# A change to a kernel

A Trainium2 kernel in raw Bass. Each change is traced through the code before it is run; then its result is given, and at the end why.

## The inputs

From the reference program:

~~~python
D_MODEL = 2048
BATCH = 1
SEQ = 256
DEPTH = 1
GRID_W = 64
CTX_LEN = 256
F32 = jnp.float32
HY_WIDTH = D_MODEL
HY_ORDER = 2
HY_SHORT = 3
HY_BANDS = 16
HY_EMB = 2 * HY_BANDS + 1
HY_FFN = 64
HY_MIN_DECAY = math.log(1e-2) / 1.5
HY_MAX_DECAY = math.log(1e-2) / 0.3
SSD_INNER = 2 * D_MODEL
SSD_HEAD_DIM = 64
SSD_HEADS = SSD_INNER // SSD_HEAD_DIM
SSD_STATE = 128
SSD_GROUPS = 8
SSD_HPG = SSD_HEADS // SSD_GROUPS
SSD_CONV = 3
SSD_CHUNK = 128
SSD_CONV_DIM = SSD_INNER + 2 * SSD_GROUPS * SSD_STATE
OFF_X = HY_ORDER * HY_WIDTH + HY_WIDTH
OFF_B = OFF_X + SSD_INNER
OFF_C = OFF_B + SSD_GROUPS * SSD_STATE
OFF_DT = OFF_C + SSD_GROUPS * SSD_STATE
OFF_Z = OFF_DT + 2 * SSD_HEADS
OFF_GATE = OFF_Z + SSD_INNER
N_COLS = OFF_GATE + 2 * D_MODEL
PEER_HEADS = 8
PEER_NKEYS = 128
PEER_EXPERTS = PEER_NKEYS * PEER_NKEYS
PEER_TOPK = 16
PEER_DKEY = 256
PEER_BLOCK = 128
DEEPNORM_ALPHA = (2.0 * DEPTH) ** 0.25
DEEPNORM_BETA = (8.0 * DEPTH) ** -0.25
~~~

The reference program's inputs, by name, type and shape:

~~~text
x: float32 [1, 256, 2048]
c: float32 [1, 2048]
ctx: float32 [1, 256, 2048]
c_ctx: float32 [2048]
ada_w: float32 [1, 2048, 12288]
ada_b: float32 [1, 12288]
w_in: float32 [1, 2048, 20608]
hy_conv_w: float32 [1, 3, 6144]
hy_conv_b: float32 [1, 6144]
hy_ffn_w1: float32 [1, 33, 64]
hy_ffn_b1: float32 [1, 64]
hy_freq1: float32 [1, 64]
hy_ffn_w2: float32 [1, 64, 64]
hy_ffn_b2: float32 [1, 64]
hy_freq2: float32 [1, 64]
hy_ffn_w3: float32 [1, 64, 4096]
hy_skip: float32 [1, 2, 2048]
ssd_conv_w: float32 [1, 3, 6144]
ssd_conv_b: float32 [1, 6144]
ssd_a_log: float32 [1, 2, 64]
ssd_dt_bias: float32 [1, 2, 64]
ssd_d: float32 [1, 2, 64]
ssd_norm_w: float32 [1, 4096]
w_branch_hy: float32 [1, 2048, 2048]
w_branch_ssd: float32 [1, 4096, 2048]
w_out: float32 [1, 2048, 2048]
ln1_g: float32 [1, 2048]
ln1_b: float32 [1, 2048]
peer_wq: float32 [1, 2048, 2048]
peer_subkeys: float32 [1, 8, 2, 128, 128]
peer_u: float32 [1, 16384, 2048]
peer_v: float32 [1, 16384, 2048]
ln2_g: float32 [1, 2048]
ln2_b: float32 [1, 2048]
~~~

## The kernel

This version passes the check below. Parts that the changes do not touch are left out, as marked.

~~~python
from contextlib import ExitStack
import numpy as np
import concourse.bass as bass
from concourse import mybir
ALU = mybir.AluOpType
ACT = mybir.ActivationFunctionType
AX = mybir.AxisListType.X
F32 = mybir.dt.float32
U32 = mybir.dt.uint32
P = 128
D = 2048
T = 256
TT = T // P
KT = D // P
# ... lines 15 to 21 left out
HALF = P // 2
CH = 512
NCHUNK = D // CH
ORDER = 2
# ... lines 26 to 28 left out
MOD_TILES = 2 * NCHUNK * RING
# ... lines 30 to 49 left out
        self.sem, self.base, self.k, self.per, self.it = sem, 0, 0, 0, None
# ... lines 51 to 63 left out
def span(lo, n):
    return slice(lo, lo + n) if isinstance(lo, int) else bass.ds(lo, n)
# ... lines 66 to 89 left out
def block_a(nc, m, d):
    with ExitStack() as ctx:
# ... lines 92 to 94 left out
        def sem(name):
            handle = ctx.enter_context(nc.semaphore(name))
            m.spent.append(handle.num)
            return handle
        ps = m.ps
        F0, ABS, ADA, DFT, MISC = 0, 2, 3, 4, 7
        cvec = sb("cvec", [P, KT, 2])
        xin = sb("xin", [P, 2 * TT, D])
        stats = sb("stats", [P, 2 * TT, 4, 6])
        mv = sb("mv", [P, 2 * TT, 2])
        x_var = sb("x_var", [P, 2 * TT])
        x_rstd = sb("x_rstd", [P, 2 * TT])
# ... lines 107 to 116 left out
        w3 = sb("w3", [P, NCHUNK, ORDER, CH])
        window = sb("window", [P, NCHUNK, TT, CH])
        skip = sb("skip", [1, ORDER * D])
        sel2 = sb("sel2", [P, 2])
        hw = sb("hw", [P, 3, TT, CH])
        habs = sb("habs", [P, TT, CH])
        habs_sum = sb("habs_sum", [P, CH])
        hinv = sb("hinv", [P, CH])
        hdiff = sb("hw_difference", [P, 2, CH])
        hf = sb("hf", [P, 3, CH])
        ada_rows = sb("ada_rows", [P, CH])
        wdt = sb("wdt", [P, KT, P])
        first = sem("first_small_loaded")
        small = sem("small_loaded")
# ... lines 131 to 137 stand in the diff
        ff_arg = sem("ffn_arguments")
        ff_sin = sem("ffn_sines")
        ada_a = sem("ada_rows_copied")
        ada_pe = sem("ada_rows_turned")
        mod_c = sem("modulation_columns")
        f3_mm = sem("filter_rows_projected")
        f_win = sem("filter_windowed")
        f_abs = sem("filter_abs")
        f_half = sem("filter_abs_halves_added")
        f_sum = sem("filter_abs_summed")
        f_eps = sem("filter_sums_read")
        f_norm = sem("filter_normalised")
        f_diff = sem("filter_halves_subtracted")
        f_dft = sem("filter_transformed")
        f_out = sem("filter_copied")
        f_stored = sem("filter_stored")
        st = sem("dve_step")
        x_varied = sem("variances")
        x_std = sem("standard_deviations")
        x_normed = sem("x_normalised")
        x_tr = sem("x_transposed")
        mod_v = sem("late_tiles_modulated_by_dve")
        mod_a = sem("tiles_modulated_by_act")
# ... lines 161 to 167 stand in the diff
            @block.sync
            def _(sp):
                def filter_piece(n):
                    for half in range(2):
                        sp.dma_start(w3[half * 64:(half + 1) * 64, n], d.hy_w3[n]).then_inc(piece_in[n], 16)
                    sp.dma_start(window[:, n], d.window[n]).then_inc(piece_in[n], 16)
                for dst, src in ((feats, d.feats), (w1, d.hy_w1), (w2, d.hy_w2), (ffp, d.hy_ffp), (cvec, d.cvec)):
                    sp.dma_start(dst[:], src).then_inc(first, 16)
                for s in range(RING):
                    sp.dma_start(m.ring[:, s, :], d.w_mod[s]).then_inc(m.w_full[s], 16)
                filter_piece(0)
                sp.dma_start(xin[:, 0:TT, :], d.x).then_inc(x_loaded[0], 16)
                for dst, src in ((m.adab, d.adab), (skip, d.hy_skip), (sel2, d.sel2)):
                    sp.dma_start(dst[:], src).then_inc(small, 16)
                sp.dma_start(dftf[:], d.dft_fwd).then_inc(dft_in, 16)
                sp.dma_start(xin[:, TT:2 * TT, :], d.ctx).then_inc(x_loaded[1], 16)
                for s in range(1, SLOTS):
# ... lines 185 to 193 stand in the diff
            @block.gpsimd
            def _(pool):
                nc.gpsimd.memset(m.csil[:], 0.0).then_inc(consts, 1)
                nc.gpsimd.memset(m.ones[:], 1.0).then_inc(consts, 1)
                pool.wait_ge(consts, 2)
                for dst, op, sign in ((m.ident, ALU.is_equal, 1), (m.mask_f, ALU.is_ge, -1), (m.mask_b, ALU.is_ge, 1)):
# ... lines 200 to 205 stand in the diff
                    nc.gpsimd.tensor_tensor(habs_sum[:], habs[:, 0, :], habs[:, 1, :], ALU.add).then_inc(f_half, 1)
            @block.scalar
            def _(act):
# ... lines 209 to 221 stand in the diff
                        act.wait_ge(ada_pe, s)
                    nc.scalar.copy(ada_rows[:], ps[:, ADA, :]).then_inc(ada_a, 1)
                def absolute(s):
                    act.wait_ge(f_win, TT * s + TT)
                    if s:
                        act.wait_ge(f_half, s)
                    nc.scalar.activation(habs[:], hw[:, s % 3], ACT.Abs).then_inc(f_abs, 1)
                def modulate(k):
                    act.wait_ge(x_tr, k + 1)
                    act.wait_ge(mod_c, 2 * (k // 4) + 2)
                    for s in range(2):
                        nc.scalar.activation(m.mT[:, k, s * T:(s + 1) * T], ps[:, bank_of(k), s * T:(s + 1) * T], ACT.Identity,
                                             bias=m.modc[:, k, s:s + 1], scale=m.modc[:, KT + k, s:s + 1]).then_inc(mod_a, 1)
                act.wait_ge(first, 80)
                act.wait_ge(consts, 1)
                nc.scalar.activation(m.csil[:, :, 0:2], cvec[:], ACT.Silu).then_inc(csilu, 1)
# ... lines 238 to 263 stand in the diff
                def sine_argument(n, src, bias, freq):
                    arg, k = harg[0:n, :], hk[0:n, :]
                    t = c.inc(nc.vector.tensor_scalar(arg, src, bias, freq, ALU.add, ALU.mult))
                    v.wait_ge(st, t)
                    t = c.inc(nc.vector.tensor_scalar(k, arg, 1.0 / (2 * np.pi), SIN_MAGIC, ALU.mult, ALU.add))
                    v.wait_ge(st, t)
                    t = c.inc(nc.vector.tensor_scalar(k, k, -SIN_MAGIC, None, ALU.add))
                    for part in TWO_PI_PARTS:
                        v.wait_ge(st, t)
                        t = c.inc(nc.vector.scalar_tensor_tensor(arg, k, -part, arg, ALU.mult, ALU.add))
                    v.wait_ge(st, t)
                    nc.vector.tensor_scalar(arg, arg, 3.1415925, -3.1415925, ALU.min, ALU.max).then_inc(ff_arg, 1)
                def normalise_x(n):
                    rows = range(TT * n, TT * n + TT)
                    of = slice(TT * n, TT * n + TT)
                    v.wait_ge(x_loaded[n], 16)
                    for t in rows:
                        for q in range(4):
                            k = c.inc(nc.vector.bn_stats(stats[:, t, q, :], xin[:, t, q * 512:(q + 1) * 512]))
                    v.wait_ge(st, k)
                    for t in rows:
                        k = c.inc(nc.vector.bn_aggr(mv[:, t, :], stats[:, t]))
                    v.wait_ge(st, k)
                    nc.vector.tensor_scalar(x_var[:, of], mv[:, of, 1], 1e-6, None, ALU.add).then_inc(x_varied, 1)
                    v.wait_ge(x_std, n + 1)
# ... lines 289 to 294 stand in the diff
                def windowed(s):
                    v.wait_ge(f3_mm, s + 1)
                    if s >= 3:
                        v.wait_ge(f_dft, s - 2)
                    for t in range(TT):
                        nc.vector.tensor_tensor(hw[:, s % 3, t, :], ps[:, F0 + t, :], window[:, s // 2, t, :], ALU.mult).then_inc(f_win, 1)
# ... lines 301 to 307 stand in the diff
                    h = hw[:, s % 3]
                    v.wait_ge(f_sum, s + 1)
                    nc.vector.tensor_scalar(hinv[:], ps[:, ABS, :], 1e-6, None, ALU.add).then_inc(f_eps, 1)
                    v.wait_ge(f_eps, s + 1)
                    n = c.inc(nc.vector.reciprocal(hinv[:], hinv[:]))
                    v.wait_ge(st, n)
                    n = c.inc(nc.vector.tensor_tensor(h, h, hinv[:].unsqueeze(1).to_broadcast([P, TT, CH]), ALU.mult))
                    v.wait_ge(st, n)
                    row = hw[0:1, s % 3, 1, :]
                    nc.vector.tensor_tensor(row, row, skip[:, s // 2 * CH + s % 2 * D:s // 2 * CH + s % 2 * D + CH],
                                            ALU.add).then_inc(f_norm, 1)
                    v.wait_ge(f_norm, s + 1)
                    if s >= 2:
                        v.wait_ge(f_dft, s - 1)
                    nc.vector.tensor_tensor(hdiff[:, s % 2, :], hw[:, s % 3, 0, :], hw[:, s % 3, 1, :], ALU.subtract).then_inc(f_diff, 1)
                def modulate(k):
                    v.wait_ge(x_tr, k + 1)
                    for s in range(2):
                        nc.vector.tensor_scalar(m.mT[:, k, s * T:(s + 1) * T], ps[:, bank_of(k), s * T:(s + 1) * T],
                                                m.modc[:, KT + k, s:s + 1], m.modc[:, k, s:s + 1],
                                                ALU.mult, ALU.add).then_inc(mod_v, 1)
                v.wait_ge(first, 80)
                v.wait_ge(ff_mm, 1)
                sine_argument(64, ps[0:64, MISC, 0:T], ffp[0:64, 0:1], ffp[0:64, 1:2])
# ... lines 332 to 352 stand in the diff
                    pe.wait_ge(f_half, s + 1)
                    if s:
                        pe.wait_ge(f_eps, s)
# ... lines 356 to 365 stand in the diff
                    if s % 2 == 0:
# ... lines 367 to 381 stand in the diff
                            mm = nc.tensor.matmul(ps[32 * g:32 * g + 32, ADA, :], m.csil[:, 4 * kk + g, :],
                                                  m.ring[:, slot, g * CH:(g + 1) * CH], start=(kk == 0), stop=(kk == RING - 1))
                        mm.then_inc(m.w_used, 1)
                def transpose(k):
                    for t in range(2 * TT):
                        mm = nc.tensor.transpose(ps[:, bank_of(k), t * P:(t + 1) * P], xin[:, t, k * P:(k + 1) * P], m.ident[:])
                    mm.then_inc(x_tr, 1)
                def transform(s):
                    pe.wait_ge(f_norm, s + 1)
                    if s:
                        pe.wait_ge(f_out, s)
                    for b in range(2):
                        for t in range(TT):
                            nc.tensor.matmul(ps[:, DFT + b, :], dftf[:, 2 * b + t, :], hw[:, s % 3, t, :],
                                             start=(t == 0), stop=(t == TT - 1))
                    pe.wait_ge(f_diff, s + 1)
# ... lines 398 to 403 stand in the diff
                nc.tensor.matmul(ps[0:64, MISC, 0:T], w1[:], feats[:], start=True, stop=True).then_inc(ff_mm, 1)
                pe.wait_ge(ff_sin, 1)
# ... lines 406 to 445 stand in the diff
            return ctx.enter_context(nc.sbuf_tensor(name, shape, dt))
        def sem(name):
            return ctx.enter_context(nc.semaphore(name))
        ps = m.ps
        NCONV = 2 + XTILES + 6
        taps = sb("taps", [P, GROUPS, NCONV, 4])
        norm_w = sb("norm_w", [P, GROUPS, XTILES])
        dskip2 = sb("dskip2", [P, 2, GROUPS, XTILES])
        dskip = sb("dskip", [P, GROUPS, XTILES])
        tap = sb("tap_g", [P, NCONV, 4])
        nw = sb("nw_g", [P, XTILES])
        dsk = sb("dsk_g", [P, XTILES])
# ... lines 458 to 477 left out
        wend, after, ones_t = (chain[:, T * n:T * n + T] for n in range(12, 15))
# ... lines 479 to 492 left out
        small = sem("b_small_loaded")
# ... lines 494 to 532 left out
        with nc.Block() as block:
            @block.sync
            def _(sp):
                sp.sem_clear(range(min(m.spent), max(m.spent) + 1))
                sp.dma_start(dtp[:], d.dtp).then_inc(dtp_in, 16)
                sp.dma_start(taps[:], d.taps).then_inc(small, 16)
                sp.dma_start(norm_w[:], d.norm_w).then_inc(small, 16)
                sp.dma_start(dskip2[:], d.ssd_d).then_inc(small, 16)
# ... lines 541 to 584 left out
            def _(act):
# ... lines 586 to 589 left out
                def silu(g, ci):
# ... lines 591 to 594 left out
                    elif ci == 0:
# ... lines 596 to 617 left out
                def group(g, head):
# ... lines 619 to 643 left out
                    for t in range(TT):
                        dia = slice(t * P, (t + 1) * P)
                        nc.scalar.activation(w[:, :, t, dia], w[:, :, t, dia], ACT.Exp).then_inc(off_a, 1)
                    act.wait_ge(off_a, 3 * g + 3)
                    for r in range(2):
                        first, second = slice(r * P, r * P + P), slice((1 - r) * P, (1 - r) * P + P)
# ... lines 650 to 673 left out
                    nc.scalar.activation(rstd[:], var[:], ACT.Sqrt).then_inc(sd_a, 1)
# ... lines 675 to 683 left out
            def _(v):
# ... lines 685 to 693 left out
                def ada_products(g, n, head):
                    for b in range(2):
                        v.wait_ge(ada_in[b], 64 * g + 8 * n + 16)
                        for j in range(ADA_K):
                            k = ADA_K * (n + b) + j
                            if k:
                                v.wait_ge(ada_used, 16 * g + k)
                                nc.vector.scalar_tensor_tensor(adas[:], adat[:, b, j, :], m.csil[:, k, 0:1], adas[:],
                                                               ALU.mult, ALU.add).then_inc(ada_used, 1)
                            else:
                                if not head:
                                    v.wait_ge(ada_pe, g)
                                nc.vector.tensor_scalar(adas[:], adat[:, b, j, :], m.csil[:, k, 0:1], None, ALU.mult).then_inc(ada_used, 1)
# ... lines 707 to 732 left out
                fwd, bwd = slice(0, 64), slice(64, P)
# ... lines 734 to 757 left out
                v.wait_ge(small, 48)
                n = c.inc(nc.vector.tensor_tensor(dskip[:], dskip2[:, 0], dskip2[:, 1], ALU.add))
                v.wait_ge(st, n)
                def group(g, head):
# ... lines 762 to 767 left out
                    for ci in range(2 + XTILES):
                        s = 1 if ci == 1 else 2
                        side_taps(g, ci, ci, conv[:, ci % 2, 0:s * T].rearrange("p (s t) -> p s t", t=T), s)
                        if ci >= 2:
                            ada_products(g, 2 * (ci - 2), head)
# ... lines 773 to 796 left out
                    for t in range(TT):
                        dia = slice(t * P, (t + 1) * P)
                        for h in range(HPG):
                            n = c.inc(nc.vector.tensor_scalar(w[:, h, t, dia], rows[:, 0, h, dia], cu[:, t, 0, h:h + 1],
                                                              None, ALU.subtract))
                    v.wait_ge(st, n)
                    for t in range(TT):
                        dia = slice(t * P, (t + 1) * P)
                        for h in range(HPG):
                            last = nc.vector.scalar_tensor_tensor(w[:, h, t, dia], rows[:, 1, h, dia], cu[:, t, 1, h:h + 1],
                                                                  w[:, h, t, dia], ALU.subtract, ALU.min)
# ... lines 808 to 820 left out
                    for t in range(TT):
                        dia = slice(t * P, (t + 1) * P)
# ... lines 823 to 827 left out
                    for t in range(TT):
                        dia = slice(t * P, (t + 1) * P)
# ... lines 830 to 862 left out
            def _(pe):
# ... lines 864 to 888 left out
                def group(g, head):
                    for k in range(GROUP_TILES - 1):
                        if 4 <= k < 10 or k >= 14:
                            pe.wait_ge(conv_v, 24 * g + 2 * (k - 4 if k < 10 else k - 8) + 2)
                        elif k >= 10:
# ... lines 894 to 929 left out
                    for i in range(XTILES):
                        if i >= 2:
                            pe.wait_ge(yg_v, 8 * g + 2 * (i - 2) + 1)
                        for half in range(2):
                            h = 2 * i + half
                            out = ps[half * HEAD:(half + 1) * HEAD, 6 + i % 2, 0:T]
                            of_head = slice(h * HEAD, (h + 1) * HEAD)
# ... lines 937 to 953 left out
def block_c(nc, m, d):
    with ExitStack() as ctx:
        def sb(name, shape, dt=F32):
            return ctx.enter_context(nc.sbuf_tensor(name, shape, dt))
        def sem(name):
            return ctx.enter_context(nc.semaphore(name))
        ps = m.ps
        CT = CH // P
        GC = GATE_TILES // NCHUNK
# ... lines 963 to 965 left out
        hf = sb("hf_c", [P, ORDER, 4, CH])
        vt = sb("vt", [P, TT, CH])
        g1t = sb("g1t", [P, TT, CH])
        zt = sb("zt", [P, TT, CH])
        diff = sb("halves_difference", [P, CH])
        yf = sb("yf", [P, 4, CH])
        pa = sb("pa", [P, 2, CH])
        pb = sb("pb", [P, 2, CH])
        small = sem("c_small_loaded")
        vg_in = sem("v_g1_loaded")
        g2_in = sem("g2_loaded")
        hf_in = [sem("spectrum_1_loaded"), sem("spectrum_2_loaded")]
# ... lines 978 to 980 left out
        dft = sem("spectra_of_input")
        mul = sem("spectra_multiplied")
        yf_p = sem("product_spectra")
        inv_pe = sem("back_in_time")
        z_v = sem("z_gated")
        out_v = sem("hyena_gated")
        gate_a = sem("gates_ready")
        with nc.Block() as block:
            @block.sync
            def _(sp):
                def load_u(kinds, c, s):
                    for g in range(2):
# ... lines 993 to 1002 stand in the diff
                with sp.Fori(0, NCHUNK - 1) as c:
                    for k in range(GC):
                        sp.wait_ge(m.w_used, GC * c + (START_C + k + 1))
                        load_ring(d.w_stream, GC * c + (N_B + RING + k), k % RING)
                        if k == 3:
# ... lines 1008 to 1017 stand in the diff
                for k in range(RING):
                    sp.wait_ge(m.w_used, START_C + N_C - GC + k + 1)
                    load_ring(d.w_stream, N_B + N_C - RING + k, k)
                for k in range(RING):
                    sp.wait_ge(m.w_used, START_C + N_C - RING + k + 1)
                    load_ring(d.w_mix, k, k)
            @block.gpsimd
            def _(pool):
                with pool.Fori(0, NCHUNK) as c:
                    for o in range(ORDER):
                        if o == 0:
# ... lines 1029 to 1034 left out
                        nc.gpsimd.tensor_tensor(diff[:], src[:, 0, :], src[:, 1, :], ALU.subtract).then_inc(diff_p, 1)
# ... lines 1036 to 1040 left out
                        nc.gpsimd.tensor_tensor(yf[:, 0, :], pa[:, 0, :], pa[:, 1, :], ALU.subtract).then_inc(yf_p, 1)
# ... lines 1042 to 1044 left out
            def _(act):
                with act.Fori(0, NCHUNK) as c:
# ... lines 1047 to 1051 left out
                        for t in range(TT):
                            act.wait_ge(tr, 2 * TT * c + TT * n + t + 1)
                            nc.scalar.copy(dst[:, t, :], ps[:, 2 + t, :]).then_inc(tr_a, 1)
                    gates([0, 1])
                    act.wait_ge(dft, 2 * c)
                    copies(0, vt)
                    gates([2])
                    act.wait_ge(z_v, TT * c)
                    copies(1, g1t)
                    gates(range(3, GC))
            @block.vector
            def _(v):
# ... lines 1064 to 1070 stand in the diff
                        nc.vector.tensor_tensor(pb[:], spectrum, hf[:, o, 1::-1, :], ALU.mult).then_inc(mul, 1)
                        if o == 0:
                            v.wait_ge(inv_pe, 4 * c)
                        else:
                            v.wait_ge(inv_pe, 4 * c + 2)
                        nc.vector.tensor_tensor(yf[:, 2:4, :], ps[:, 6, :].unsqueeze(1).to_broadcast([P, 2, CH]), hf[:, o, 2:4, :],
                                                ALU.mult).then_inc(mul, 1)
                        if o == 0:
                            for t in range(TT):
                                v.wait_ge(inv_pe, 4 * c + t + 1)
                                v.wait_ge(tr_a, 2 * TT * c + TT + t + 1)
                                nc.vector.tensor_tensor(zt[:, t, :], g1t[:, t, :], ps[:, 2 + t, :], ALU.mult).then_inc(z_v, 1)
# ... lines 1083 to 1088 left out
            def _(pe):
                with pe.Fori(0, NCHUNK) as c:
# ... lines 1091 to 1105 left out
                    def transform(src, o):
                        for b in range(2):
                            for t in range(TT):
                                nc.tensor.matmul(ps[:, 4 + b, :], fwd[:, 2 * b + t, :], src[:, t, :],
                                                 start=(t == 0), stop=(t == TT - 1))
                        pe.wait_ge(diff_p, 2 * c + o + 1)
                        nc.tensor.matmul(ps[:, 6, :], fwd[:, 4, :], diff[:], start=True, stop=True).then_inc(dft, 1)
                    pe.wait_ge(gate_a, GC * c)
                    gates([0, 1])
                    pe.wait_ge(small, 32)
# ... lines 1116 to 1121 left out
                    transform(vt, 0)
# ... lines 1123 to 1133 left out
                    transform(zt, 1)
# ... lines 1135 to 1147 left out
        def sem(name):
            return ctx.enter_context(nc.semaphore(name))
        ps = m.ps
# ... lines 1151 to 1202 left out
def row_stats(nc, v, c, stats, mv, src, chunk):
# ... lines 1204 to 1207 left out
    return c.inc(nc.vector.bn_aggr(mv, stats[:, 0:n, :]))
def scale_shift(nc, v, c, rows, mean, rstd, g, b):
    for x, mu in zip(rows, mean):
        t = c.inc(nc.vector.scalar_tensor_tensor(x, x, mu, g, ALU.subtract, ALU.mult))
# ... lines 1212 to 1215 left out
def block_e(nc, m, d):
    with ExitStack() as ctx:
        def sb(name, shape, dt=F32):
            return ctx.enter_context(nc.sbuf_tensor(name, shape, dt))
        def sem(name):
            return ctx.enter_context(nc.semaphore(name))
        ps = m.ps
# ... lines 1223 to 1229 left out
        mv = sb("e_mv", [P, TT, 2])
# ... lines 1231 to 1252 left out
        with nc.Block() as block:
# ... lines 1254 to 1263 left out
            def _(act):
                act.wait_ge(var_v, 1)
                nc.scalar.activation(rstd[:], var[:], ACT.Sqrt).then_inc(sd_a, 1)
                act.wait_ge(var_v, 2)
                nc.scalar.activation(rstd[:], var[:], ACT.Sqrt).then_inc(sd_a, 1)
# ... lines 1269 to 1275 left out
                for blk in range(4):
# ... lines 1277 to 1280 left out
                    nc.scalar.activation(qr[:, 4 * blk:4 * blk + 4], qvar[:, 4 * blk:4 * blk + 4], ACT.Sqrt).then_inc(sd_a, 1)
            @block.vector
            def _(v):
# ... lines 1284 to 1288 left out
                for q_ in range(4):
                    cols = slice(512 * q_, 512 * q_ + 512)
                    v.wait_ge(m.w_used, START_OUT + 4 * q_ + 4)
                    for t in range(TT):
                        n = c.inc(nc.vector.tensor_tensor(tmp[:, t, :], gt1[:, cols], ps[:, 2 * (q_ % 2) + t, :], ALU.mult))
                    v.wait_ge(st, n)
                    for t in range(TT):
                        nc.vector.scalar_tensor_tensor(m.h[:, t, cols], m.h[:, t, cols], ALPHA, tmp[:, t, :],
                                                       ALU.mult, ALU.add).then_inc(mix_v, 1)
                    v.wait_ge(mix_v, TT * q_ + TT)
                    for t in range(TT):
                        n = c.inc(nc.vector.bn_stats(stats[:, t, q_, :], m.h[:, t, cols]))
                def deviations(turn, n):
                    v.wait_ge(st, n)
                    for t in range(TT):
                        n = c.inc(nc.vector.bn_aggr(mv[:, t, :], stats[:, t]))
                    v.wait_ge(st, n)
                    nc.vector.tensor_scalar(var[:], mv[:, :, 1], 1e-6, None, ALU.add).then_inc(var_v, 1)
# ... lines 1307 to 1311 left out
                scale_shift(nc, v, c, [m.h[:, t, :] for t in range(TT)], [mv[:, t, 0:1] for t in range(TT)],
# ... lines 1313 to 1317 left out
                for t in range(TT):
                    nc.vector.tensor_scalar(m.h2[:, t, :], m.h[:, t, :], mv[:, t, 0:1], rstd[:, t:t + 1],
                                            ALU.subtract, ALU.mult).then_inc(h2_v, 1)
# ... lines 1321 to 1334 left out
                for blk in range(4):
                    v.wait_ge(q_a, 2 * blk + 2)
                    each = [(4 * blk + 2 * a + t, q[:, t, (2 * blk + a) * 256:(2 * blk + a + 1) * 256]) for a in range(2) for t in range(TT)]
                    of_blk = slice(4 * blk, 4 * blk + 4)
# ... lines 1339 to 1349 left out
                    for i, a in each:
                        nc.vector.tensor_scalar(a, a, qmv[:, i, 0:1], qr[:, i:i + 1], ALU.subtract, ALU.mult).then_inc(q_v, 1)
            @block.tensor
            def _(pe):
                def square(start, of, base_free):
                    with pe.Fori(0, 2) as i:
                        for b in range(2):
                            base_free(i, b)
                            for kq in range(4):
                                slot = await_tile(pe, m, start, 4 * b + kq, 8, i)
                                for kk in range(4):
                                    k = 4 * kq + kk
                                    for t in range(TT):
                                        mm = nc.tensor.matmul(ps[:, 2 * b + t, :], m.mT[:, k, of + t * P:of + (t + 1) * P],
# ... lines 1364 to 1379 left out
def block_f(nc, m, d):
    with ExitStack() as ctx:
        def sb(name, shape, dt=F32):
            return ctx.enter_context(nc.sbuf_tensor(name, shape, dt))
        def sem(name):
            return ctx.enter_context(nc.semaphore(name))
        ps = m.ps
        S = TOPK // 2
# ... lines 1388 to 1419 left out
        mv = sb("f_mv", [P, 2])
# ... lines 1421 to 1423 left out
        small = sem("f_small_loaded")
# ... lines 1425 to 1452 left out
        with nc.Block() as block:
            @block.sync
            def _(sp):
                sp.dma_start(keys.rearrange("p a b -> p (a b)"), d.keys.rearrange("p a b c -> p (a b c)")).then_inc(keys_in, 16)
                sp.dma_start(iota[:], d.iota).then_inc(small, 16)
# ... lines 1458 to 1468 left out
            def _(pool):
                with pool.Fori(0, TT * HP) as i:
                    for h in range(2):
                        pool.wait_ge(idx_v, 2 * i + (h + 1))
                        for slots, table, into, free in ((u_slot, d.peer_u, u_in, u_free), (v_slot, d.peer_v, v_in, v_free)):
                            for n in range(S):
                                pool.wait_ge(free, 2 * S * i + (S * h + n + 1))
                                pool.sem_inc(turns, 1)
# ... lines 1477 to 1484 left out
            def _(act):
# ... lines 1486 to 1513 left out
                for t in range(TT):
                    act.wait_ge(var_v, t + 1)
                    nc.scalar.activation(rstd[:], var[:], ACT.Sqrt).then_inc(sd_a, 1)
            @block.vector
            def _(v):
# ... lines 1519 to 1522 left out
                def select(unit):
# ... lines 1524 to 1556 left out
                    nc.vector.tensor_scalar(arg[:], top[:], top[:, 0:1], None, ALU.subtract).then_inc(arg_v, 1)
# ... lines 1558 to 1584 left out
                v.wait_ge(small, 16)
# ... lines 1586 to 1615 left out
                for t in range(TT):
# ... lines 1617 to 1619 left out
                    for b in range(4):
                        cols = slice(b * 512, (b + 1) * 512)
                        n = c.inc(nc.vector.tensor_tensor(f[:, cols], gt2[:, cols], ps[:, 4 * t + b, :], ALU.mult))
# ... lines 1623 to 1625 left out
                    n = row_stats(nc, v, c, stats, mv[:], h, 512)
                    v.wait_ge(st, n)
                    nc.vector.tensor_scalar(var[:], mv[:, 1:2], 1e-6, None, ALU.add).then_inc(var_v, 1)
# ... lines 1629 to 1632 left out
                    if t == 0:
                        nc.vector.tensor_scalar(h, h, mv[:, 0:1], rstd[:], ALU.subtract, ALU.mult).then_inc(norm_v, 1)
                        v.wait_ge(norm_v, 1)
                v.wait_ge(rows_in[1], 32)
                half = [slice(k * D // 2, (k + 1) * D // 2) for k in range(2)]
                for k in range(2):
                    n = c.inc(nc.vector.scalar_tensor_tensor(h[:, half[k]], h[:, half[k]], mv[:, 0:1], lng[:, half[k]], ALU.subtract, ALU.mult))
# ... lines 1640 to 1643 left out
            def _(pe):
# ... lines 1645 to 1668 left out
                for t in range(TT):
                    for b in range(4):
                        mm = nc.tensor.matmul(ps[:, 4 * t + b, :], zero[:], m.h2[:, t, b * 512:(b + 1) * 512], start=True, stop=False)
                    if t == 0:
                        mm.then_inc(v_free, S)
                    with pe.Fori(0, HP) as i:
                        for h in range(2):
                            for n in range(S):
                                step = 2 * i + (2 * HP * t + h)
                                pe.wait_ge(dia_a, S * step + (n + 1))
                                pe.wait_ge(v_in[n], 16 * step + 16)
                                for b in range(4):
                                    mm = nc.tensor.matmul(ps[:, 4 * t + b, :], dia[:, n, :], v_slot[n][:, b * 512:(b + 1) * 512], start=False, stop=False)
                                mm.then_inc(v_free, 1)
                    for b in range(4):
# ... lines 1684 to 1690 stand in the diff
    "mod_rows": (4 * KT, P),
}
class Args:
    pass
def build(nc, d):
    with ExitStack() as ctx:
        m = Args()
        def sb(name, shape, dt=F32):
            return ctx.enter_context(nc.sbuf_tensor(name, shape, dt))
        m.ps = ctx.enter_context(nc.psum_tensor("ps", [P, 8, 512], F32))
        m.ring = sb("ring", [P, RING, KT * P])
        m.w_full = [ctx.enter_context(nc.semaphore(f"ring_slot_{s}_full")) for s in range(RING)]
# ... lines 1703 to 1730 left out
def shape_constants():
# ... lines 1732 to 1753 left out
    window = np.exp((-dist[:, None] * deltas[None]).astype(np.float64)).reshape(TT, P, NCHUNK, CH).transpose(2, 1, 0, 3)
    return {"dft_fwd": fwd, "dft_inv": inv, "feats": feats, "window": window,
            "iota": np.tile(np.arange(TOPK), (P, 1)), "sel2": np.arange(P)[:, None] % 32 == np.arange(2)[None]}
# ... lines 1757 to 1761 left out
def layouts(i):
    a = {k: np.ascontiguousarray(v) for k, v in i.items()}
    p = {k: v[0] for k, v in a.items() if k not in ("x", "c", "ctx", "c_ctx")}
    hy = (ORDER + 1) * D
# ... lines 1766 to 1780 left out
    def cols(v):
        return np.ascontiguousarray(v.reshape(-1, P).T)
    out = {
# ... lines 1784 to 1786 left out
        "adab": cols(p["ada_b"]),
        "w_stream": np.concatenate(order),
        "w_mod": p["ada_w"][:, :2 * D].reshape(RING, 4, P, 2, NCHUNK, CH).transpose(4, 3, 0, 2, 1, 5).reshape(MOD_TILES, P, 4 * CH),
        "w_ada": p["ada_w"][:, ADA_FIRST * P:].reshape(ADA_TILES, ADA_K, P, GROUPS, ADA_COLS).transpose(3, 0, 2, 1, 4)
                 .reshape(GROUPS * ADA_TILES, P, ADA_K, ADA_COLS),
        "w_dt": win[off_dt].reshape(P, KT, P),
# ... lines 1793 to 1798 left out
        "norm_w": cols(p["ssd_norm_w"]).reshape(P, GROUPS, XTILES),
        "hy_w1": p["hy_ffn_w1"], "hy_w2": np.concatenate([p["hy_ffn_w2"]] * 2, 1),
        "hy_w3": p["hy_ffn_w3"].reshape(64, ORDER, NCHUNK, CH).transpose(2, 0, 1, 3),
# ... lines 1802 to 1824 left out
~~~

## The check

Each version is built for the chip and then run in the instruction-level simulator with its race detector on. The run must end, and the outputs must be finite and agree with the reference within bounds. A version can fail by a data race, a semaphore race, a deadlock, NaN or inf, wrong values, a read of memory that it has not written, or a refusal by the build. The simulator fills memory that was never written with NaN and refuses most reads of bytes that still belong to an earlier tile.

## Change 1, to the kernel above

~~~diff
--- before.py
+++ after.py
@@ -131,7 +131,8 @@
         dft_in = sem("dft_matrix_loaded")
         x_loaded = [sem("x_loaded"), sem("ctx_loaded")]
         piece_in = [sem(f"filter_piece_{n}_loaded") for n in range(NCHUNK)]
-        wdt_loaded = sem("wdt_loaded")
+        wdt_loaded = [sem(f"wdt_part_{n}_loaded") for n in range(3)]
+        x_sd = sem("ctx_deviations_ready")
         consts = sem("consts_made")
         csilu = sem("c_silu_done")
         ff_mm = sem("ffn_products")
@@ -161,7 +162,7 @@
         SLOTS = ORDER * NCHUNK
         LATE = 2 * (SLOTS - 2)
         def bank_of(k):
-            return F0 + k % 2 if k < LATE else (F0, F0 + 1, ADA, F0)[k - LATE]
+            return F0 + k % 2 if k < LATE else (F0, F0 + 1, ABS, F0)[k - LATE]
         def tiles_of(s):
             return range(2 * (s - 2), 2 * s - 2) if 2 <= s < SLOTS else ()
         with nc.Block() as block:
@@ -185,9 +186,11 @@
                     for b in range(RING):
                         sp.wait_ge(m.w_used, RING * (s - 1) + b + 1)
                         sp.dma_start(m.ring[:, b, :], d.w_mod[RING * s + b]).then_inc(m.w_full[b], 16)
-                    if s % 2 and s < SLOTS - 1:
+                    if s % 2 == 0:
+                        sp.dma_start(wdt[:, 5 * (s // 2 - 1):5 * (s // 2 - 1) + 5 + (s == 6), :],
+                                     d.w_dt[:, 5 * (s // 2 - 1):5 * (s // 2 - 1) + 5 + (s == 6), :]).then_inc(wdt_loaded[s // 2 - 1], 16)
+                    elif s < SLOTS - 1:
                         filter_piece((s + 1) // 2)
-                sp.dma_start(wdt[:], d.w_dt).then_inc(wdt_loaded, 16)
                 for b in range(RING):
                     sp.wait_ge(m.w_used, START_B + b - RING + 1)
                     sp.dma_start(m.ring[:, b, :], d.w_stream[b]).then_inc(m.w_full[b], 16)
@@ -200,6 +203,11 @@
                     nc.gpsimd.affine_select(out=dst[:], in_=m.ones[:], compare_op=op, fill=0.0, base=0,
                                             pattern=[[-sign, P]], channel_multiplier=sign).then_inc(consts, 1)
                 for s in range(SLOTS):
+                    if s == 2:
+                        pool.wait_ge(x_sd, 1)
+                        for t in range(TT, 2 * TT):
+                            nc.gpsimd.tensor_scalar(xin[:, t, :], xin[:, t, :], mv[:, t, 0:1], x_rstd[:, t:t + 1],
+                                                    ALU.subtract, ALU.mult).then_inc(x_normed, 1)
                     pool.wait_ge(f_abs, s + 1)
                     if s:
                         pool.wait_ge(f_sum, s)
@@ -209,13 +217,10 @@
                 def copy_spectrum(s):
                     act.wait_ge(f_dft, s + 1)
                     if s:
-                        act.wait_ge(f_stored, 48 * s)
+                        act.wait_ge(f_stored, 16 * s)
                     nc.scalar.copy(hf[:], ps[:, DFT:DFT + 3, :]).then_inc(f_out, 1)
                     act.wait_ge(f_out, s + 1)
-                    spec = d.hf[s]
-                    act.dma_start(spec[:, 0:3 * CH], hf[:].rearrange("p a b -> p (a b)")).then_inc(f_stored, 16)
-                    act.dma_start(spec[0:HALF, 3 * CH:4 * CH], hf[HALF:P, 2, :]).then_inc(f_stored, 16)
-                    act.dma_start(spec[HALF:P, 3 * CH:4 * CH], hf[0:HALF, 2, :]).then_inc(f_stored, 16)
+                    act.dma_start(d.hf[s], hf[:].rearrange("p a b -> p (a b)")).then_inc(f_stored, 16)
                 def copy_ada(s):
                     act.wait_ge(m.w_used, RING * s + RING)
                     if s:
@@ -238,26 +243,28 @@
                 for n, dst in enumerate((h1, h2)):
                     act.wait_ge(ff_arg, n + 1)
                     nc.scalar.activation(dst[:], harg[0:(64, P)[n], :], ACT.Sin).then_inc(ff_sin, 1)
-                for s in range(SLOTS):
-                    if s >= 3:
-                        copy_spectrum(s - 3)
-                    if s == 0:
-                        copy_ada(s)
-                    absolute(s)
-                    if s < 2:
-                        act.wait_ge(x_varied, s + 1)
-                        of = slice(TT * s, TT * s + TT)
-                        nc.scalar.activation(x_rstd[:, of], x_var[:, of], ACT.Sqrt).then_inc(x_std, 1)
-                    if s:
-                        copy_ada(s)
+                def x_deviation(n):
+                    act.wait_ge(x_varied, n + 1)
+                    of = slice(TT * n, TT * n + TT)
+                    nc.scalar.activation(x_rstd[:, of], x_var[:, of], ACT.Sqrt).then_inc(x_std, 1)
+                copy_ada(0)
+                absolute(0)
+                x_deviation(0)
+                absolute(1)
+                x_deviation(1)
+                for s in range(1, SLOTS):
+                    if s >= 2:
+                        copy_spectrum(s - 2)
+                    if s < SLOTS - 1:
+                        absolute(s + 1)
+                    copy_ada(s)
                     for k in tiles_of(s):
                         modulate(k)
-                copy_spectrum(SLOTS - 3)
+                copy_spectrum(SLOTS - 2)
                 modulate(LATE + 1)
-                copy_spectrum(SLOTS - 2)
+                copy_spectrum(SLOTS - 1)
                 modulate(LATE + 3)
-                copy_spectrum(SLOTS - 1)
-                act.wait_ge(f_stored, 48 * SLOTS)
+                act.wait_ge(f_stored, 16 * SLOTS)
             @block.vector
             def _(v):
                 c = Count(st)
@@ -289,6 +296,9 @@
                     k = c.inc(nc.vector.reciprocal(x_rstd[:, of], x_rstd[:, of]))
                     v.wait_ge(st, k)
                     newton_rsqrt(nc, v, c, x_rstd[:, of], x_var[:, of], x_tmp[:, of])
+                    if n:
+                        v.sem_inc(x_sd, 1)
+                        return
                     for t in rows:
                         nc.vector.tensor_scalar(xin[:, t, :], xin[:, t, :], mv[:, t, 0:1], x_rstd[:, t:t + 1],
                                                 ALU.subtract, ALU.mult).then_inc(x_normed, 1)
@@ -301,7 +311,7 @@
                 def modulation(s):
                     lo = KT * (s % 2) + 4 * (s // 2)
                     v.wait_ge(ada_pe, s + 1)
-                    cols = ps[:, MISC, 8 * s:8 * s + 8].rearrange("p (a b) -> p a b", b=2)
+                    cols = ps[:, ADA, 0:8].rearrange("p (a b) -> p a b", b=2)
                     bias = m.adab[:, lo:lo + 4].unsqueeze(2).to_broadcast([P, 4, 2])
                     nc.vector.scalar_tensor_tensor(m.modc[:, lo:lo + 4, :], cols, float(s % 2), bias, ALU.add, ALU.add).then_inc(mod_c, 1)
                 def normalise_filter(s):
@@ -332,21 +342,24 @@
                 v.wait_ge(ff_mm, 2)
                 sine_argument(P, ps[:, MISC, 0:T], ffp[:, 2:3], ffp[:, 3:4])
                 v.wait_ge(small, 48)
-                for s in range(SLOTS):
-                    if s % 2 == 0:
-                        v.wait_ge(piece_in[s // 2], 48)
-                    windowed(s)
-                    if s:
-                        modulation(s - 1)
-                    if s < 2:
-                        normalise_x(s)
-                    if s:
-                        normalise_filter(s - 1)
+                v.wait_ge(piece_in[0], 48)
+                windowed(0)
+                windowed(1)
+                normalise_x(0)
+                normalise_filter(0)
+                for s in range(1, SLOTS):
+                    modulation(s - 1)
+                    if s < SLOTS - 1:
+                        if s % 2:
+                            v.wait_ge(piece_in[(s + 1) // 2], 48)
+                        windowed(s + 1)
+                    if s == 1:
+                        normalise_x(1)
+                    normalise_filter(s)
                 modulation(SLOTS - 1)
                 v.wait_ge(mod_c, SLOTS)
                 for k in (LATE, LATE + 2):
                     modulate(k)
-                normalise_filter(SLOTS - 1)
             @block.tensor
             def _(pe):
                 def sum_absolutes(s):
@@ -356,10 +369,8 @@
                     nc.tensor.matmul(ps[:, ABS, :], m.ones[:], habs_sum[:], start=True, stop=True).then_inc(f_sum, 1)
                 def turn_ada(s):
                     pe.wait_ge(ada_a, s + 1)
-                    if s:
-                        pe.wait_ge(mod_c, s)
                     for j in range(4):
-                        mm = nc.tensor.matmul(ps[:, MISC, 8 * s + 2 * j:8 * s + 2 * j + 2], ada_rows[:, j * P:(j + 1) * P], sel2[:],
+                        mm = nc.tensor.matmul(ps[:, ADA, 2 * j:2 * j + 2], ada_rows[:, j * P:(j + 1) * P], sel2[:],
                                               start=True, stop=True)
                     mm.then_inc(ada_pe, 1)
                 def filter_rows(s):
@@ -367,15 +378,15 @@
                         pe.wait_ge(piece_in[s // 2], 48)
                     if s:
                         pe.wait_ge(f_win, TT * s)
-                    if s >= 3:
-                        pe.wait_ge(mod_a, 4 * (s - 2))
+                    if s >= 4:
+                        pe.wait_ge(mod_a, 4 * (s - 3))
                     for t in range(TT):
                         rows = slice(64 * t, 64 * t + 64)
                         mm = nc.tensor.matmul(ps[:, F0 + t, :], h2[rows, t * P:(t + 1) * P], w3[rows, s // 2, s % 2, :], start=True, stop=True)
                     mm.then_inc(f3_mm, 1)
                 def ada_products(s):
                     if s:
-                        pe.wait_ge(ada_a, s)
+                        pe.wait_ge(mod_c, s)
                     for kk in range(RING):
                         slot = await_tile(pe, m, 0, RING * s + kk)
                         for g in range(4):
@@ -398,6 +409,8 @@
                     nc.tensor.matmul(ps[:, DFT + 2, :], dftf[:, 4, :], hdiff[:, s % 2, :], start=True, stop=True).then_inc(f_dft, 1)
                 def project_dt(tiles):
                     for k in tiles:
+                        if k % 5 == 0 and k < 15:
+                            pe.wait_ge(wdt_loaded[k // 5], 16)
                         mm = nc.tensor.matmul(ps[:, MISC, :], wdt[:, k, :], m.mT[:, k, :], start=(k == 0), stop=(k == KT - 1))
                     return mm
                 pe.wait_ge(first, 80)
@@ -406,40 +419,45 @@
                 nc.tensor.matmul(ps[:, MISC, 0:T], w2[:], h1[:], start=True, stop=True).then_inc(ff_mm, 1)
                 pe.wait_ge(csilu, 1)
                 pe.wait_ge(consts, 5)
-                for s in range(SLOTS):
-                    if s == 0:
-                        ada_products(s)
-                        pe.wait_ge(ff_sin, 2)
-                        filter_rows(s)
-                        pe.wait_ge(small, 48)
-                    else:
-                        sum_absolutes(s - 1)
-                        turn_ada(s - 1)
-                        filter_rows(s)
-                        ada_products(s)
+                ada_products(0)
+                pe.wait_ge(ff_sin, 2)
+                filter_rows(0)
+                pe.wait_ge(small, 48)
+                filter_rows(1)
+                sum_absolutes(0)
+                for s in range(1, SLOTS):
+                    turn_ada(s - 1)
+                    if s < SLOTS - 1:
+                        filter_rows(s + 1)
+                    if s >= 2:
+                        sum_absolutes(s)
+                    ada_products(s)
+                    if s == 1:
+                        sum_absolutes(s)
+                        pe.wait_ge(dft_in, 16)
                     if s == 2:
                         pe.wait_ge(x_normed, 2 * TT)
-                        pe.wait_ge(dft_in, 16)
                     for k in tiles_of(s):
-                        pe.wait_ge(f_win, TT * s + TT)
+                        pe.wait_ge(f_win, TT * min(s + 2, SLOTS))
                         transpose(k)
-                    if s >= 2:
-                        transform(s - 2)
+                    if s >= 3:
+                        pe.wait_ge(mod_a, 4 * (s - 2))
+                        project_dt(tiles_of(s - 1))
+                    transform(s - 1)
                 turn_ada(SLOTS - 1)
-                sum_absolutes(SLOTS - 1)
                 pe.wait_ge(mod_a, 2 * LATE)
+                pe.wait_ge(f_eps, SLOTS)
                 for k in range(LATE, LATE + 3):
                     transpose(k)
-                transform(SLOTS - 2)
+                project_dt(tiles_of(SLOTS - 1))
+                transform(SLOTS - 1)
                 pe.wait_ge(mod_v, 2)
                 transpose(LATE + 3)
-                pe.wait_ge(wdt_loaded, 16)
-                pe.wait_ge(mod_c, SLOTS)
-                project_dt(range(LATE))
-                transform(SLOTS - 1)
                 pe.wait_ge(mod_v, 4)
+                pe.wait_ge(mod_a, 2 * LATE + 2)
+                project_dt(range(LATE, LATE + 3))
                 pe.wait_ge(mod_a, 2 * LATE + 4)
-                project_dt(range(LATE, KT))
+                project_dt(range(LATE + 3, KT))
 def block_b(nc, m, d):
     with ExitStack() as ctx:
         def sb(name, shape, dt=F32):
@@ -993,10 +1011,14 @@
                         sp.dma_start(u[:, g, kinds, :], d.u_hy[2 * c + g, kinds].rearrange("k p t -> p k t")).then_inc(s, 16)
                 def load_ring(src, n, s):
                     sp.dma_start(m.ring[:, s, 0:src.shape[2]], src[n]).then_inc(m.w_full[s], 16)
+                def load_hf(n, o):
+                    sp.dma_start(hf[:, o, 0:3, :].rearrange("p a b -> p (a b)"), d.hf[n]).then_inc(hf_in[o], 16)
+                    sp.dma_start(hf[0:HALF, o, 3, :], d.hf[n, HALF:P, 2 * CH:3 * CH]).then_inc(hf_in[o], 16)
+                    sp.dma_start(hf[HALF:P, o, 3, :], d.hf[n, 0:HALF, 2 * CH:3 * CH]).then_inc(hf_in[o], 16)
                 vg, g2 = slice(0, 4), slice(4, 6)
                 load_u(vg, 0, vg_in)
                 for o in range(ORDER):
-                    sp.dma_start(hf[:, o].rearrange("p a b -> p (a b)"), d.hf[o]).then_inc(hf_in[o], 16)
+                    load_hf(o, o)
                 load_u(g2, 0, g2_in)
                 sp.dma_start(fwd[:], d.dft_fwd).then_inc(small, 16)
                 sp.dma_start(inv[:], d.dft_inv).then_inc(small, 16)
@@ -1008,10 +1030,10 @@
                             sp.wait_ge(tr, 2 * TT * c + 2 * TT)
                             load_u(vg, c + 1, vg_in)
                             sp.wait_ge(mul, 6 * c + 3)
-                            sp.dma_start(hf[:, 0].rearrange("p a b -> p (a b)"), d.hf[ORDER * c + ORDER]).then_inc(hf_in[0], 16)
+                            load_hf(ORDER * c + ORDER, 0)
                         if k == 6:
                             sp.wait_ge(mul, 6 * c + 6)
-                            sp.dma_start(hf[:, 1].rearrange("p a b -> p (a b)"), d.hf[ORDER * c + ORDER + 1]).then_inc(hf_in[1], 16)
+                            load_hf(ORDER * c + (ORDER + 1), 1)
                         if k == 7:
                             sp.wait_ge(out_v, 2 * c + 2)
                             load_u(g2, c + 1, g2_in)
@@ -1064,7 +1086,7 @@
                 with v.Fori(0, NCHUNK) as c:
                     for o in range(ORDER):
                         v.wait_ge(dft, 2 * c + o + 1)
-                        v.wait_ge(hf_in[o], 16 * c + 16)
+                        v.wait_ge(hf_in[o], 48 * c + 48)
                         v.wait_ge(yf_p, 4 * c + 2 * o)
                         spectrum = ps[:, 4:6, :]
                         nc.vector.tensor_tensor(pa[:], spectrum, hf[:, o, 0:2, :], ALU.mult).then_inc(mul, 1)
@@ -1684,7 +1706,7 @@
                         mm = nc.tensor.matmul(ps[:, 4 * t + b, :], zero[:], m.h2[:, t, b * 512:(b + 1) * 512], start=False, stop=True)
                     mm.then_inc(ffn_pe, 1)
 SCRATCH = {
-    "hf": (ORDER * NCHUNK, P, 4 * CH),
+    "hf": (ORDER * NCHUNK, P, 3 * CH),
     "cum_rows": (P, 3 * P),
     "u_hy": (GROUPS, 6, P, T),
     "y_ssd": (GROUPS, P, XTILES * T),
~~~

### Trace

1. The hunks, in order.
- `wdt_loaded` becomes three semaphores and `x_sd` is new.
- `bank_of`: late tile 14 moves from ADA to ABS (bank 2).
- SP: wdt arrives in three parts at s=2, 4, 6.
- Pool: normalises `xin` rows 2 and 3 before slot 2.
- ACT `copy_spectrum`: one store instead of three, `f_stored` 16 per slot.
- ACT loop: `absolute` runs a slot ahead, spectra lag by two.
- DVE `normalise_x(1)`: ends at `v.sem_inc(x_sd, 1)`.
- `modulation`/`turn_ada`: columns in ADA[0:8] instead of MISC.
- DVE loop: `windowed` a slot ahead.
- PE: `filter_rows` waits `mod_a` 4*(s-3) from s=4, `ada_products` waits `mod_c`, `project_dt` waits parts, new loop and tail.
- Block C: `load_hf` makes three loads, `hf_in` 48 per round.
- SCRATCH `hf` is 3*CH wide.

2. Constants: SLOTS = 8, LATE = 12, RING = 4 (16 k-tiles in fours). `tiles_of(2)` = 0,1; `tiles_of(6)` = 8,9; `tiles_of(7)` = 10,11.

3. wdt parts. s=2 loads 0:5, s=4 loads 5:10, s=6 loads 10:16, into semaphores 0, 1, 2. `project_dt` waits at k = 0, 5, 10, and k=15 rides on part 2. Every column is covered.

4. Pool normalisation. Does `v.sem_inc(x_sd, 1)` fire before `x_rstd` is finished? The Trainium skill says a sequencer increment waits for dispatch only, so a preceding wait or an explicit drain is needed. The body of `newton_rsqrt` is left out, but its next reader for n=0 is a DVE `tensor_scalar` that takes `x_rstd` as a scalar with no printed wait between; a passing same-engine read of that kind needs a wait or an explicit drain inside the helper. `mv` is covered by `v.wait_ge(st, k)`. The operands are all SBUF, so Pool may read them. `x_normed` gets 2 from DVE and 2 from Pool, and PE waits for the total, 4. No fault is found here.

5. Spectra. `act.wait_ge(f_stored, 16 * s)` leaves one store in flight at a time, so the count is whole. In block C, row 3 of `hf` receives partitions 64:128 of column block 2 in its lower half and 0:64 in its upper half, the same swap that the removed stores made. Three loads give 48; DVE waits 48c+48; the next round is issued only after `mul` 6c+3 or 6c+6, which follow that wait and all three reads. This closes.

6. ADA bank. `turn_ada(s-1)` waits `ada_a` s, so ACT has read the rows. DVE waits `ada_pe` s. `ada_products(s)` waits `mod_c` s, so the eight columns have been read. For s=1 these are 1, 1, 1; for s=7, 7, 7, 7. The removed `mod_c` wait in `turn_ada` is replaced by the one in `ada_products`, earlier on PE. This holds, also for the `has_written` bits, since each turn is a single started matmul.

7. Does the new order deadlock? First trips: PE `filter_rows(1)` needs `f_win` 2 from `windowed(0)`; `sum_absolutes(0)` needs `f_half` 1, through Pool from ACT `absolute(0)`, which follows `copy_ada(0)` on `w_used` 4. DVE `normalise_x(0)` gets `x_std` 1 next on ACT. At s=1, `turn_ada(0)` leads on PE and `modulation(0)` leads on DVE; `windowed(2)` follows `filter_rows(2)`; `normalise_x(1)` gets `x_std` 2; `ada_products(1)` has `mod_c` 1; `sum_absolutes(1)` has `f_half` 2; `normalise_filter(1)` then has `f_sum` 2. At s=2 Pool needs `x_sd`, set in DVE trip 1, and PE needs `f_win` 8 from `windowed(3)`, which needs `f_dft` 1. A middle trip, s=4: `filter_rows(5)` waits `mod_a` 8, from tiles 0 to 3, with `mod_c` 2 for those. ACT's tiles 4,5 need `mod_c` 4, from `modulation(3)` in DVE trip 4. At the tail `f_eps` 8 comes from DVE trip 7 and `mod_c` 8 after `turn_ada(7)`. No cycle appears.

8. `hw` slots. `windowed(s+1)` overwrites slot (s-2)%3 and waits `f_dft` s-1, which is `transform(s-2)`. This closes. MISC: once the FFN products are read (`ff_sin` 2), only `project_dt` writes it, so its group may stay open between other banks' matmuls.

9. Banks F0 and F0+1 are shared by `filter_rows` and the transposes, read by DVE `windowed` and ACT `modulate`, and in the tail bank F0 by DVE `modulate` too. Who frees them of ACT's reads before the next transposes?
- Trip 3: `filter_rows(4)` waits `mod_a` 4 = tiles 0,1. Then the transposes of 2,3 are safe.
- Trip 6: `filter_rows(7)` waits `mod_a` 16 = tiles 0 to 7. Then 8,9 go into banks 0,1.
- Trip 7: `if s < SLOTS - 1:` skips `filter_rows`. Tiles 10,11 need `mod_a` 20.
The only such wait, `pe.wait_ge(mod_a, 4 * (s - 2))` = 20, stands after the `transpose(k)` loop of that trip.

10. Could another wait in trip 7 imply it? ACT trip 6 runs `copy_spectrum(4)`, `absolute(7)`, `copy_ada(6)`, then `modulate(8)`, `modulate(9)`. PE trip 7 before the transposes:
- `turn_ada(6)` waits `ada_a` 7: `copy_ada(6)`, before the modulates.
- `sum_absolutes(7)` waits `f_half` 8, through Pool from `absolute(7)`, also before them, and `f_eps` 7 from DVE `normalise_filter(6)`, which needs PE's sums and transforms.
- `ada_products(7)` waits `mod_c` 7, from `turn_ada(6)`, and the ring loads, which SP gates on `w_used`.
- `pe.wait_ge(f_win, TT * min(s + 2, SLOTS))` is 16: `windowed(7)`, gated by `f3_mm` 8 and `f_dft` 5.
In trip 6 PE's later `transform(5)` waits `f_out` 5, from `copy_spectrum(4)`, again earlier on ACT. `f_out` 6 would prove it, but `transform(6)` comes after the transposes. `transpose` itself, as printed, has no wait.

11. So nothing orders ACT's read of bank 0 in `modulate(8)` before PE's `transpose(10)` writing bank 0 at the same columns; 9 and 11 likewise in bank 1. The Trainium skill says engines are ordered only by semaphores, and that a PE write with a ScalarE read in one bank × quadrant is a collision. The usual delay of `ada_products(7)` may part them in time, but that is not an order.

12. Tail. `mod_a` 24 precedes tiles 12 to 14, `f_eps` 8 frees ABS for tile 14, and `mod_v` 2 frees bank 0 for tile 15. `project_dt` waits `mod_v` 4 and `mod_a` 26, then 28. These hold.

13. Ranking: one fault found, present on every schedule as a missing order: the last trip lost the `mod_a` 20 wait when `filter_rows` moved a slot ahead. No deadlock or build refusal was seen before it. The forecast is a data race on PSUM banks 0 and 1 at trip 7.

Verdict before the run: it fails with a data race (chance of passing: 5 in 100).

### Result

The version failed with a data race.

~~~text
PsumBankConflict: PSUM bank conflict (core 0): PE WRITE(ps) and the earlier Activation READ(ps) both use PSUM bank 0, partitions 0-31, and nothing orders them: the earlier instruction is Activation instruction #48 and engine PE is only synchronized with Activation instructions through #46.
Prior Instruction I-295 : ACT Activation out=[dt.float32@mT_set+4352:[[8192, 128], [1, 256]]] in=[dt.float32@ps_set+256:[[4096, 128], [1, 256]], dt.float32@modc_set+17:[[192, 128], [1, 1]], dt.float32@modc_set+49:[[192, 128], [1, 1]], 0] func=ActivationFunctionType.Identity  update:S[tiles_modulated_by_act]++1
Current Instruction I-958 :  PE Matmult wait:S[filter_windowed]>=16 out=[dt.float32@ps_set:[[4096, 128], [1, 128]]] in=[dt.float32@ident_set:[[128, 128], [1, 128]], dt.float32@xin_set+1280:[[8192, 128], [1, 128]]] start_tensor_calc=True stop_tensor_calc=True is_transpose=True tile_size=(128, 128) tile_position=(0, 0) 
~~~

## Trying a fix

Steps 9 to 11 found it. Activation #48 is `modulate(8)`, second half (`ps`+256, `modc`+17 and +49); I-958 is `transpose(10)` (`xin`+1280). PE is synchronized only through #46, so the `mod_a` 20 wait must precede the trip-7 transposes.

~~~diff
--- before.py
+++ after.py
@@ -438,9 +438,10 @@
                     if s == 2:
                         pe.wait_ge(x_normed, 2 * TT)
+                    if s >= 3:
+                        pe.wait_ge(mod_a, 4 * (s - 2))
                     for k in tiles_of(s):
                         pe.wait_ge(f_win, TT * min(s + 2, SLOTS))
                         transpose(k)
                     if s >= 3:
-                        pe.wait_ge(mod_a, 4 * (s - 2))
                         project_dt(tiles_of(s - 1))
                     transform(s - 1)
~~~

At s=7 the wait counts 20, tiles 0 to 9, so both banks are read before tiles 10 and 11 are written. Trips 3 to 6 already wait for that count in `filter_rows`. ACT's trip-6 modulates need only trip-6 work of PE and DVE, so no cycle arises. `project_dt` keeps its order. The remaining risk is a second fault in the tail or block C, which the first run never reached; recounting both shows none. Chance of passing: 88 in 100.

The patched version passed the check.

The run confirms the order of events and the recount of the tail and block C in the simulator, though the patched version was not run on a chip. The patch cures the fault: PE now waits for the reads themselves. It gives up the trip-7 start of tiles 10 and 11 before those reads end. "Need only trip-6 work of PE and DVE" omits Pool: `absolute(7)`, ahead of them on ACT, waits for `f_half` 7.

## Why change 1 failed

Before the change `filter_rows(s)` ran in each trip, and from s=3 its wait, `4 * (s - 2)`, protected the transposes behind it, in the last trip too.

The deciding rule is in the result and the Trainium skill's PSUM page: a PE write and a ScalarE read in one bank and quadrant need an order, even at disjoint columns. It measures collisions as error 1004 with wrong reads, so a chip is exposed if they overlap in time (not run). It is also exposed if `transpose(10)` writes first, since its four writes cover the columns that `modulate(8)` reads.

The trace in hindsight. The trace's forecast was right; steps 9 to 11 decided it.

Step 6 is false in "each turn is a single started matmul": `for j in range(4)` issues four, each with `start=True`, to separate columns; the closure stands.

Step 4 rested on the left-out body of `newton_rsqrt`. The patched version passed with the `x_sd` increment and the tail of step 12 unchanged, and with the loop order of step 7 changed by the moved wait alone, which settles those doubts for the simulator only. The trace named no second fault, and none showed.

To carry over. When a producer is moved a slot ahead and skipped in the last trip, check that every wait inside it that also protected another user of its PSUM banks still runs before that user in that last trip, or that another wait gives the same order.
